# A change to a kernel

A Trainium2 kernel in raw Bass. Each change is traced through the code before it is run; then its result is given, and at the end why.

## The inputs

From the reference program:

~~~python
D_MODEL = 1024
BATCH = 1
SEQ = 256
DEPTH = 2
DEC_BATCH = 8
DEC_SEQ = 1
PAST_LEN = 256
PAGE_SIZE = 128
N_A_LAYERS = DEPTH // 2
N_B_LAYERS = DEPTH - N_A_LAYERS
N_DENSE = (DEPTH + 1) // 2
N_MOE = DEPTH // 2
GLA_HEADS = 4
GLA_KEY_DIM = D_MODEL // 2
GLA_VAL_DIM = D_MODEL
GLA_DK = GLA_KEY_DIM // GLA_HEADS
GLA_DV = GLA_VAL_DIM // GLA_HEADS
GLA_GATE_RANK = 16
GLA_GATE_NORM = 16.0
GLA_CHUNK = 64
GLA_IN_DIM = 2 * GLA_KEY_DIM + 2 * GLA_VAL_DIM + GLA_GATE_RANK
SB_HEADS = 16
SB_HEAD_DIM = D_MODEL // SB_HEADS
SB_QBLOCK = 128
SB_BIAS_INIT = -7.0
D_FF = 2816
N_EXPERTS = 8
TOP_K = 2
D_FF_EXPERT = 3584
EPS = 1e-6
kernel_name = "yoco_gla_stickbreaking_adaln_decoder_step"
~~~

The reference program's inputs, by name, type and shape:

~~~text
x_prompt: float32 [1, 256, 1024]
x_sample: float32 [8, 1, 1024]
cache_k: float32 [20, 128, 16, 64]
cache_v: float32 [20, 128, 16, 64]
state_gla: float32 [1, 8, 4, 128, 256]
page_table: int32 [8, 2]
c_prompt: float32 [1, 1024]
c_sample: float32 [8, 1024]
ada_w: float32 [2, 1024, 6144]
ada_b: float32 [2, 6144]
norm_mix: float32 [2, 1024]
norm_ffn: float32 [2, 1024]
gla_w_in: float32 [1, 1024, 3088]
gla_w_gate2: float32 [1, 16, 512]
gla_b_gate: float32 [1, 512]
gla_norm: float32 [1, 256]
gla_w_out: float32 [1, 1024, 1024]
kv_norm: float32 [1024]
kv_ada_w: float32 [1024, 2048]
kv_ada_b: float32 [2048]
kv_w: float32 [1024, 2048]
sb_w_q: float32 [1, 1024, 1024]
sb_b: float32 [1, 16]
sb_w_out: float32 [1, 1024, 1024]
ffn_w_gate_up: float32 [1, 1024, 5632]
ffn_w_down: float32 [1, 2816, 1024]
moe_w_router: float32 [1, 1024, 8]
moe_b_router: float32 [1, 8]
moe_w_gate_up: float32 [1, 8, 1024, 7168]
moe_w_down: float32 [1, 8, 3584, 1024]
final_norm: float32 [1024]
final_ada_w: float32 [1024, 2048]
final_ada_b: float32 [2048]
~~~

## The kernel

This version passes the check below. Parts that the changes do not touch are left out, as marked.

~~~python
from contextlib import ExitStack
import concourse.bass as bass
from concourse import mybir
ALU = mybir.AluOpType
ACT = mybir.ActivationFunctionType
AX = mybir.AxisListType
F32 = mybir.dt.float32
F32R = mybir.dt.float32r
U32 = mybir.dt.uint32
I32 = mybir.dt.int32
P = 128
D = 1024
KC = D // P
TP = 256
NB = 8
T = TP + NB
TT = 3
TOK = [P, P, NB]
NC9 = 1 + NB
STRIP = 32
STRIPS = P // STRIP
GH, DK, DV, C = 4, 128, 256, 64
NCH = TP // C
HALF = C // 2
GR = 16
SH, SD = 16, 64
PAGES = 2
FF, FE, NE = 2816, 3584, 8
FFC, FEC = FF // P, FE // P
DOWN_ROWS = -(-FFC // KC)
EPS = 1e-6
EXP_CAP = 43.0
S0 = 4
RING = 3
UNITS = 4
QUART = 1024
AHEAD = UNITS - 1
CAP = 128
TURN_ROWS_AT, SPLIT_ROWS_AT, GATE_ROWS_AT = 66, 70, 40
TILE = 4096
MIX0, FFN0, MIX1, KV, FFN1, FINAL = range(6)
IN_GLA, IN_GLA_OUT, IN_FFN, IN_Q, IN_KV, IN_SB_OUT = range(6)
IN_OF = {FFN0: IN_FFN, MIX1: IN_Q, KV: IN_KV}
SHORT, SHORT_IN = list(IN_OF), list(IN_OF.values())
LONG_NO = {MIX0: 0, FFN1: 1, FINAL: 2}
ROOT_NO = {MIX0: 0, FFN0: 1, MIX1: 2, FFN1: 3, FINAL: 4}
SHIFT = {MIX0: 0, FFN0: 24, KV: 96, MIX1: 48, FFN1: 72, FINAL: 112}
SCALE = {MIX0: 8, FFN0: 32, KV: 104, MIX1: 56, FFN1: 80, FINAL: 120}
GAIN = {MIX0: 0, FFN0: 16, KV: 32, MIX1: 8, FFN1: 24, FINAL: 40}
GATE = {MIX0: 16, FFN0: 40, MIX1: 64, FFN1: 88}
GLA_GAIN, GLA_BIAS, VEC_B = 48, 50, 54
ADA_ORDER = [*range(16), *range(24, 28), *range(16, 24), *range(28, 32)]
ADA_GROUPS = ((0, (0, 1)), (4, (2, 3)), (16, (4, 5)), (18, (4, 5)), (20, (6, 7)), (22, (6, 7)), (28, (2, 3)))
BEHIND_SUMS = {FFN0: 16, MIX1: 18, KV: 20}
ADA_STARTS = [start for start, _ in ADA_GROUPS]
ADA_BANKS = [[banks for start, banks in ADA_GROUPS if start <= i][-1][i % 2] for i in range(len(ADA_ORDER))]
ADA_NEEDED = {MIX0: 4, FFN0: 12, MIX1: 16, KV: 20, FFN1: 26, FINAL: 32}
STREAM = ([("ada", i) for i in range(4)] + [("gla_in", i) for i in range(6)] + [("ada", i) for i in range(4, 16)]
# ... lines 59 to 65 left out
TILE_AT = {k: n for n, k in enumerate(STREAM)}
STAYS = {("k_cache", 1): ("k_cache", 0), ("kv", 3): ("kv", 1)}
SLOT_AT, BEFORE = [], []
# ... lines 69 to 71 left out
BASE = SLOT_AT[-1] + 1
LAST_IN = [max(n for n, s in enumerate(SLOT_AT) if s == (BASE + j) % RING) for j in range(RING)]
PER_E = 21
WORK = 13 * 1024 + 96
WORK3 = WORK - 3 * P - SH
SPLIT = [t for t in STREAM if t[0] not in ("k_cache", "v_cache", "ada")]
UNIT_AT = {t: 4 * n for n, t in enumerate(SPLIT)}
LATE = [UNIT_AT[kind, 0] + m for kind in ("gla_in", "gla_out", "sb_out") for m in range(AHEAD)]
NU = 4 * len(SPLIT)
BLOCKS = ([("gla_in", i) for i in range(24)] + [("gla_out", i) for i in range(8)] + [("ffn_up", i) for i in range(44)]
          + [("ffn_down", i) for i in range(8)] + [("sb_q", i) for i in range(8)] + [("kv", i) for i in range(16)]
          + [("sb_out", i) for i in range(8)])
BLOCK_AT = {k: n for n, k in enumerate(BLOCKS)}
BY_ACT = ("gla_in", "kv", "sb_q")
NEVER = -1.0e30
Q_ROWS = 3
PAGES_DURING = {1: (0, 0), 2: (0, 1), 3: (1, 0), 4: (1, 1), 7: (0, 2), 8: (0, 3), 9: (1, 2), 10: (1, 3), 13: (0, 4),
                14: (0, 5), 15: (1, 4)}
PAGES_AFTER = ((1, 5), (0, 6), (0, 7), (1, 6), (1, 7))
ADA_DURING = {0: 22, 1: 23, 3: 24, 4: 25, 6: 26, 7: 27}
OWN_DURING = {2: 0, 3: 1, 5: 2, 6: 3}
TURNS = [(t, q) for q in range(4) for t in range(TT)]
TURN_AFTER = {5: 0, 6: 1, 7: 2, 9: 3, 10: 4, 11: 5, 13: 6, 14: 7, 15: 8}
def build(nc, A, O, cap=CAP):
    y_prompt, y_sample, k_prompt, v_prompt, gla_prompt, k_sample, v_sample, gla_sample = O
    ctx = ExitStack()
    with ctx:
        def sb(name, shape, dt=F32):
            return ctx.enter_context(nc.sbuf_tensor(name, shape, dt))
        def sem(name):
            return ctx.enter_context(nc.semaphore(name))
        ring = [sb(f"ring{i}", [P, TILE]) for i in range(RING)]
        x = sb("x", [P, KC, T])
        h = sb("h", [P, KC, T])
        w_hi = [sb(f"w_hi{i}", [P, QUART], F32R) for i in range(UNITS)]
        w_lo = [sb(f"w_lo{i}", [P, QUART], F32R) for i in range(UNITS)]
        mod = sb("mod", [P, P, NC9])
        gain = sb("gain", [P, 6, KC, NC9])
        vec_a = sb("vec_a", [P, P])
        vec_b = sb("vec_b", [P, VEC_B])
        rstd = sb("rstd", [P, T])
        ea = sb("ea", [P, GH, NB])
        top_i = sb("top_i", [P, TT, 8], U32)
        most = sb("most", [P, 1], I32)
        w_router = sb("w_router", [P, KC, NE])
        sb_bias = sb("sb_bias", [P, SH])
        router_bias = sb("router_bias", [P, NE])
        ident = sb("ident", [P, P])
        ones = sb("ones", [P, P])
        neg_after = sb("neg_after", [P, P])
        before = sb("before", [P, P])
        neg_ones = sb("neg_ones", [P, P])
        upto = sb("upto", [P, C])
        tiny = sb("tiny", [P, 1])
        of_sample = sb("of_sample", [P, NB])
        iota = sb("iota", [P, P])
        tmp8 = sb("tmp8", [P, KC, NB])
        c_pad = sb("c_pad", [P, KC, STRIP])
        ada_row = sb("ada_row", [P, 2, 512])
        psum = ctx.enter_context(nc.psum_tensor("psum", [P, 8 * 512], F32))
        pb = [psum[:, i * 512:(i + 1) * 512] for i in range(8)]
        stages = ctx.enter_context(ExitStack())
        def st_sb(stage, name, shape, dt=F32):
            return stage.enter_context(nc.sbuf_tensor(name, shape, dt))
        hh = st_sb(stages, "hh", [P, KC, T], F32R)
        hl = st_sb(stages, "hl", [P, KC, T], F32R)
        stage = ExitStack()
        big = st_sb(stage, "big", [P, 24, T])
        work = st_sb(stage, "work", [P, WORK])
        stage.close()
        def piece(at, shape, work=work):
            n = 1
            for s in shape[1:]:
                n *= s
            v = work[0:shape[0], at:at + n]
            if len(shape) == 3:
                v = v.rearrange("p (a b) -> p a b", a=shape[1])
            if len(shape) == 4:
                v = v.rearrange("p (a b c) -> p a b c", a=shape[1], b=shape[2])
            return v, at + n
        crow, at = piece(0, [NC9, D])
        csilu, at = piece(at, [NC9, D])
        at = 0
        la, at = piece(at, [P, GH, T])
        q_pad, _ = piece(0, [P, GH, NB * STRIP])
        t_abs, _ = piece(at, [P, GH, T])
        ke, _ = piece(at, [P, GH, TP])
        at += GH * T
        s0 = [piece(at + i * GH * DV, [P, GH, DV])[0] for i in range(S0)]
        cum, at = piece(at, [P, 32, HALF])
        qd, at = piece(at, [P, 32, HALF])
        kd, at = piece(at, [P, 32, HALF])
        qo, at = piece(at, [P, 16, HALF])
        ko, at = piece(at, [P, 16, HALF])
        qe, at = piece(at, [P, GH, TP])
        dec, at = piece(at, [P, 16])
        w_gate2, _ = piece(at, [GR, GH * DK])
        wr, _ = piece(at + GH * DK, [P, KC, GR])
        at += GH * DK + KC * GR
        rT, at = piece(at, [GR, T])
        ktok, at = piece(at, [P, 2, GH * DK])
        st, at = piece(at, [P, 8, C])
        state = []
        for i in range(2):
            v, at = piece(at, [P, GH, DV])
            state.append(v)
        k_rows, at = piece(at, [P, NB, DK])
        restart, _ = piece(at, [P, TP])
        rows_kv, at = piece(at, [P, 3 * P])
        ss_o, at = piece(at, [P, 2 * GH + 1])
        assert at <= WORK, at
        o_s, _ = piece(at - (2 * GH + 1) - 3 * P - NB * DK, [P, DV])
        flat = lambda v: v.rearrange("p a b -> p (a b)")
        state += [flat(big[:, 0:8, :])[:, i * GH * DV:(i + 1) * GH * DV].rearrange("p (g v) -> p g v", g=GH) for i in range(2)]
        o_tok = flat(big[:, 8:16, :])[:, 0:2 * D].rearrange("p (t d) -> p t d", t=2)
        vtok = flat(h[:])[:, 0:2 * D].rearrange("p (t d) -> p t d", t=2)
        xtok = big[:, :, :].rearrange("p a b -> p (a b)")[:, 0:TT * D].rearrange("p (t d) -> p t d", t=TT)
        stage = ExitStack()
        act_hi = st_sb(stage, "act_hi", [P, FFC, T], F32R)
        act_lo = st_sb(stage, "act_lo", [P, FFC, T], F32R)
        silu_a = st_sb(stage, "silu_a", [P, 2, T])
        act32 = st_sb(stage, "act32", [P, 2, T])
        zero_rows = st_sb(stage, "zero_rows", [P, D])
        stage.close()
        stage = ExitStack()
        kvq = st_sb(stage, "kvq", [P, 24, T])
        work3 = st_sb(stage, "work3", [P, WORK3])
        kvtok, at = piece(0, [P, TT, 2 * D], work3)
        q_row, at = piece(at, [P, D], work3)
        q_rows = [h[:].rearrange("p k t -> p (k t)")[:, i * D:(i + 1) * D] for i in range(2)] + [q_row]
        p_buf, at = piece(at, [P, 2, 2, 384], work3)
        l_buf, at = piece(at, [P, 2, 2, 384], work3)
        zs, at = piece(at, [P, PAGES, NB, STRIP], work3)
        ls, at = piece(at, [P, PAGES, NB, SH], work3)
        own_v, at = piece(at, [P, 8, SD], work3)
        qs_tok, at = piece(at, [NB, D], work3)
        own, at = piece(at, [P, 8], work3)
        sel_own, at = piece(at, [P, STRIPS], work3)
        rows_s = pb[4][:, TP:TP + KC * NB].rearrange("p (k b) -> p k b", b=NB)
        assert at <= WORK3, at
        never = st_sb(stage, "never", [P, P], F32R)
        ident_r = st_sb(stage, "ident_r", [P, P], F32R)
        sixty_fourth = st_sb(stage, "sixty_fourth", [P, P], F32R)
        bias_r = st_sb(stage, "bias_r", [P, SH], F32R)
        stage.close()
        q_scratch = nc.dram_tensor("q_scratch", [NB, D], F32)[:]
        routed = nc.dram_tensor("routed", [NE * T, D], F32)[:]
        expert_out = nc.dram_tensor("expert_out", [NE * CAP, D], F32)[:]
        expert_gated = nc.dram_tensor("expert_gated", [NE * CAP, D], F32)[:]
        last_rows = nc.dram_tensor("last_rows", [3, D], F32)[:]
        stages.close()
        stage = ExitStack()
        gate_tok = st_sb(stage, "gate_tok", [P, TT, NE])
        chosen = st_sb(stage, "chosen", [P, TT, NE])
        pos = st_sb(stage, "pos", [P, TT, NE])
        logit = st_sb(stage, "logit", [P, TT, NE])
        top = st_sb(stage, "top", [P, TT, 8])
        hit = st_sb(stage, "hit", [P, TT, NE])
        top_f = st_sb(stage, "top_f", [P, TT, 8])
        e2 = st_sb(stage, "e2", [P, 8])
        w1 = st_sb(stage, "w1", [P, 8])
        w2 = st_sb(stage, "w2", [P, 8])
        hit2 = st_sb(stage, "hit2", [P, TT, NE])
        slot_f = st_sb(stage, "slot_f", [P, TT, NE])
        slot_of_hit = st_sb(stage, "slot_of_hit", [P, 2, TT, NE])
        slot_sum = st_sb(stage, "slot_sum", [P, 2 * TT])
        row_of = st_sb(stage, "row_of", [P, 2 * TT], U32)
        row_back = st_sb(stage, "row_back", [P, 2 * TT], U32)
        lg8 = st_sb(stage, "lg8", [NE, T])
        h_tok = st_sb(stage, "h_tok", [P, TT, D])
        gathered = ExitStack()
        x_tok = st_sb(gathered, "x_tok", [P, 2, D])
        row_bc = st_sb(gathered, "row_bc", [P, 3, D])
        xe_rows = st_sb(gathered, "xe_rows", [CAP, D])
        xe_hi = st_sb(gathered, "xe_hi", [P, KC, CAP], F32R)
        xe_lo = st_sb(gathered, "xe_lo", [P, KC, CAP], F32R)
        at_hi = st_sb(gathered, "at_hi", [P, FEC, CAP], F32R)
        at_lo = st_sb(gathered, "at_lo", [P, FEC, CAP], F32R)
        silu_e = st_sb(gathered, "silu_e", [CAP, 512])
        act_e = st_sb(gathered, "act_e", [CAP, 512])
        y_e = st_sb(gathered, "y_e", [CAP, D])
        y_g = st_sb(gathered, "y_g", [CAP, D])
        gate_s = st_sb(gathered, "gate_s", [NB, 2, NB])
        square_sum = st_sb(gathered, "square_sum", [P, 2])
        squares_s = st_sb(gathered, "squares_s", [P, NB])
        gathered.close()
        last_kept = y_g[0:KC, 0:3 * P]
        back = [ring[0][:, t * 2 * D:(t + 1) * 2 * D].rearrange("p (c d) -> p c d", c=2) for t in range(2)]
        back.append(ring[1][:, 0:2 * D].rearrange("p (c d) -> p c d", c=2))
        gate_bc = st_sb(stage, "gate_bc", [P, NE, T])
        gateT = st_sb(stage, "gateT", [NE, T])
        silu_m = st_sb(stage, "silu_m", [P, 2, T])
        gated = st_sb(stage, "gated", [P, 2, T])
        act_m = st_sb(stage, "act_m", [P, FEC, T])
        stage.close()
        stage = ExitStack()
        ytok = st_sb(stage, "ytok", [P, TT, D])
        stage.close()
        def sel(b):
            return ident[0:NB, b:b + 1].to_broadcast([NB, P])
        S = {}
        def named(*names):
            for n in names:
                S[n] = sem(n)
        named("consts", "c_zero", "small_loaded", "c_loaded", "x_loaded", "vec_turned", "vec_kept",
              "c_silu", "c_turned", "c_kept",
              "x_turned", "x_kept", "hi_ready", "lo_ready", "unit_used", "ada_done", "ada_copied", "ada_turned",
              "ada_kept", "gains_ready", "squared", "ss_done", "ms_ready", "root_ready", "scaled", "h_ready", "hs_ready",
              "hh_ready", "hsh_ready", "hsl_ready", "hl_ready", "kept_act", "kept_dve", "silu_done", "act_step", "dve_step",
              "r_done", "r_kept", "out_gates", "gate_done", "log_sig", "args_ready", "exps_ready", "decayed",
              "scores_done", "scores_kept",
              "v_turned", "v_kept", "o_done", "o_scaled", "o_root", "o_rstd", "u_done", "state_ready", "kvs_turned", "kvs_kept", "k_rows_ready",
              "q_pad_ready", "outer_done", "o_turned", "o_gated", "o_hi", "os_scaled", "os_turned",
              "s_updated", *(f"s0_{what}{i}" for i in range(S0) for what in ("loaded", "stored")),
              "os_done", "state_stored", "act_ready", "act_hi_ready", "kv_turned",
              "kv_kept", "kv_stored", "qs_turned", "qs_kept", "q_stored", *(f"q_row{i}_loaded" for i in range(Q_ROWS)),
              "att_consts", "bias_ready", "z_s_ready",
              "prod0_ready", "prod1_ready", "z_done", "soft_ready",
              "l_ready", "rc_done", "p_exp", "pv_done", "abs_s", "soft_s", "l_s", "rcs_done", "args_s",
              "exps_s", "opv_done", "own_ready", "os_done_all", "os_hi", "os_lo", "logits_done",
              "gates_exp", "gates_exp_done", "gates_ready", "count_done", "most_ready", "h_tok_turned", "h_tok_kept",
              "lg_kept", "lg_turned", "routed_zero", "rows_placed", "rows_sent", "expert_rows",
              "last_sent", "last_spread", "y_e_sent", "y_back0", "y_back1", "y_back2",
              "xe_turned", "xe_hi_ready",
              "xe_lo_ready", "gate_up_kept", "e_silu", "turned", "at_hi_ready", "at_lo_ready", "y_e_kept",
              "down_part", "gateT_done", "gateT_kept", "gbc_done", "gbc_kept", "gate_half_done",
              "pair_done", "pair_silu", "pair_kept", "gated_ready", "down_done", "down_kept", "experts_done",
              "y_turned", "y_kept", "y_stored")
        for general, sparse in (("gateT_done", "once_turned"),
                             ("gateT_kept", "once_kept"),
                             ("gbc_done", "last_gains"),
                             ("gbc_kept", "y_kept_free"),
                             ("gate_half_done", "y_g_kept"),
                             ("pair_done", "x_final"),
                             ("pair_silu", "root_final"),
                             ("pair_kept", "y_final"),
                             ("gated_ready", "back_turned"),
                             ("down_done", "ss_s"),
                             ("down_kept", "sum_s"),
                             ("experts_done", "hs_final"),
                             ("y_turned", "root_s"),
                             ("y_kept", "hs_turned")):
            S[sparse] = S[general]
        loaded = [sem(f"ring_loaded{i}") for i in range(RING)]
        lands, count = [], [0] * RING
        for n, (kind, i) in enumerate(STREAM):
            count[SLOT_AT[n]] += 64 if kind in ("k_cache", "v_cache") else 32 if kind == "ffn_up" else 16
            lands.append(count[SLOT_AT[n]])
        LAND0 = list(count)
        def read_out(kind, i):
            if kind == "k_cache":
                return S["z_s_ready"], 2 * i + 2
            if kind == "v_cache":
                return S["opv_done"], STRIPS * (i + 1)
            if kind == "ada":
                return S["ada_done"], STRIPS * (i + 1)
            return S["lo_ready"], UNIT_AT[kind, i] + 4
        def quarter(raw, kind, j, ks=4):
            if kind == "up":
                return raw[:].rearrange("p (k c) -> p k c", c=512)[:, 2 * j:2 * j + 2, :]
            if kind == "down":
                return raw[:, j * D:(j + 1) * D].unsqueeze(1)
            if kind == "ffn_up":
                return raw[:].rearrange("p (k s c) -> p k s c", k=KC, s=2)[:, :, j % 2, j // 2 * P:(j // 2 + 1) * P]
            if kind == "ffn_down":
                return raw[:].rearrange("p (k c) -> p k c", k=KC)[:, 0:ks, j * P:(j + 1) * P]
            return raw[:].rearrange("p (k c) -> p k c", k=KC)[:, :, j * P:(j + 1) * P]
        def unit(v, kind, n, ks=4):
            k, c = {"up": (2, 512), "down": (1, D), "ffn_down": (ks, P)}.get(kind, (KC, P))
            return v[n % UNITS][:, 0:k * c].rearrange("p (k c) -> p k c", k=k)
        def chunks_of(kind, i):
            return min(KC, FFC - KC * (i % DOWN_ROWS)) if kind == "ffn_down" else 4
        empt, a_n, d_n = [], 0, 0
        for kind, i in BLOCKS:
            if kind in BY_ACT:
                a_n += 1
                empt.append(("kept_act", a_n))
            elif kind == "ffn_up":
                d_n += i % 2
                empt.append(("kept_dve", d_n + 1 - i % 2))
            else:
                d_n += 1
                empt.append(("kept_dve", d_n))
        block = ctx.enter_context(nc.Block())
        def slot(kind, i):
            return ring[SLOT_AT[TILE_AT[kind, i]]]
        def landed(eng, kind, i):
            n = TILE_AT[kind, i]
            eng.wait_ge(loaded[SLOT_AT[n]], lands[n])
        def expert_landed(eng, it, j):
            n = (BASE + j) % RING
            eng.wait_ge(loaded[n], it * (PER_E // RING * 16) + (LAND0[n] + 16 * (j // RING + 1)))
        def cols8(tile, n=512):
            return tile[:, 0:KC * n].rearrange("p (k c) -> p k c", k=KC)
        def rows(w, lo, n, c0=0, c1=D):
            return w[lo:lo + n * P, c0:c1].rearrange("(k p) c -> p k c", p=P)
        @block.sync
        def _(eng):
            eng.dma_start(crow[0:1, :], A["c_prompt"]).then_inc(S["c_loaded"], 16)
            eng.dma_start(crow[1:NC9, :], A["c_sample"]).then_inc(S["c_loaded"], 16)
            pages = {}
            for n, (kind, i) in enumerate(STREAM):
                dst, landing = ring[SLOT_AT[n]], loaded[SLOT_AT[n]]
                if kind == "ada" and 4 <= i < 4 + NB * PAGES:
                    b, page = (i - 4) // PAGES, (i - 4) % PAGES
                    pages[b, page] = eng.value_load(A["page_table"][b:b + 1, page:page + 1], min_val=0,
                                                    max_val=A["cache_k"].shape[0] - 1)
                if BEFORE[n] is not None:
                    eng.wait_ge(*read_out(*STREAM[BEFORE[n]]))
                if kind in ("k_cache", "v_cache"):
                    cache = A["cache_k" if kind == "k_cache" else "cache_v"].rearrange("n s h d -> n s (h d)")
                    for j in range(4):
                        b, page = 2 * i + j // 2, j % 2
                        eng.dma_start(dst[:, j * D:(j + 1) * D], cache[pages[b, page]]).then_inc(landing, 16)
                    continue
                c = i * 512
                if kind == "ada":
                    o = ADA_ORDER[i]
                    w, c = ((A["ada_w"][o // 12], (o % 12) * 512) if o < 24 else
                            (A["kv_ada_w"], (o - 24) * 512) if o < 28 else (A["final_ada_w"], (o - 28) * 512))
                    eng.dma_start(cols8(dst), rows(w, 0, KC, c, c + 512)).then_inc(landing, 16)
                elif kind == "ffn_up":
                    w = A["ffn_w_gate_up"][0].rearrange("(k p) (s c) -> p k s c", p=P, s=2)[:, :, :, i * 256:(i + 1) * 256]
                    d4 = dst[:].rearrange("p (k s c) -> p k s c", k=KC, s=2)
                    for s in range(2):
                        eng.dma_start(d4[:, :, s, :], w[:, :, s, :]).then_inc(landing, 16)
                elif kind == "ffn_down":
                    half, r = i // DOWN_ROWS, i % DOWN_ROWS
                    k = chunks_of(kind, i)
                    eng.dma_start(cols8(dst)[:, 0:k, :], rows(A["ffn_w_down"][0], r * D, k, half * 512,
                                                              half * 512 + 512)).then_inc(landing, 16)
                else:
                    w = {"gla_in": A["gla_w_in"][0], "gla_out": A["gla_w_out"][0], "kv": A["kv_w"],
                         "sb_q": A["sb_w_q"][0], "sb_out": A["sb_w_out"][0]}[kind]
                    eng.dma_start(cols8(dst), rows(w, 0, KC, c, c + 512)).then_inc(landing, 16)
            up, down = A["moe_w_gate_up"][0], A["moe_w_down"][0]
            def load(j, it):
                e, i = j // PER_E, j % PER_E
                dst = ring[(BASE + j) % RING]
                expert = it + e
                if i < 14:
                    c = (i % 2) * FE + (i // 2) * 512
                    src, to = up[expert, :, c:c + 512].rearrange("(k p) c -> p k c", p=P), cols8(dst)
                else:
                    lo = (i - 14) * 512
                    src = down[expert, lo:lo + 512, :].rearrange("(k p) c -> p k c", p=P)
                    to = dst[:].rearrange("p (k c) -> p k c", k=4)
                return to, src
            for j in range(RING):
                eng.wait_ge(*read_out(*STREAM[LAST_IN[j]]))
                to, src = load(j, 0)
                eng.dma_start(to, src).then_inc(loaded[(BASE + j) % RING], 16)
            with eng.Fori(0, NE - 1) as it:
                for j in range(RING, PER_E + RING):
                    to, src = load(j, it)
                    value = eng.snap(it * (4 * PER_E) + (NU + 4 * (j - RING) + 4))
                    eng.wait_ge(S["lo_ready"], value)
                    eng.dma_start(to, src).then_inc(loaded[(BASE + j) % RING], 16)
            for j in range(RING, PER_E):
                to, src = load(j, NE - 1)
                eng.wait_ge(S["lo_ready"], (NE - 1) * 4 * PER_E + NU + 4 * (j - RING) + 4)
                eng.dma_start(to, src).then_inc(loaded[(BASE + j) % RING], 16)
        @block.gpsimd
        def _(eng):
            eng.memset(ones[:], 1.0).then_inc(S["consts"], 1)
            eng.memset(ident[:], 0.0).then_inc(S["consts"], 1)
            eng.memset(neg_ones[:], -1.0).then_inc(S["consts"], 1)
            eng.wait_ge(S["consts"], 3)
            eng.affine_select(out=ident[:], in_=ident[:], compare_op=ALU.not_equal, fill=1.0, base=0,
                              pattern=[[-1, P]], channel_multiplier=1).then_inc(S["consts"], 1)
            eng.affine_select(out=neg_after[:], in_=neg_ones[:], compare_op=ALU.is_ge, fill=0.0, base=0,
                              pattern=[[-1, P]], channel_multiplier=1).then_inc(S["consts"], 1)
            eng.affine_select(out=before[:], in_=ones[:], compare_op=ALU.is_gt, fill=0.0, base=0,
                              pattern=[[1, P]], channel_multiplier=-1).then_inc(S["consts"], 1)
            for lo in (0, C):
                eng.wait_ge(S["consts"], 6 + lo // C)
# ... lines 448 to 516 left out
            def load_q(b):
                if b >= Q_ROWS:
                    eng.wait_ge(S["prod0_ready"], b - Q_ROWS + 1)
                    eng.wait_ge(S["prod1_ready"], b - Q_ROWS + 1)
                eng.dma_start(q_rows[b % Q_ROWS], q_scratch[b].partition_broadcast(P)).then_inc(S[f"q_row{b % Q_ROWS}_loaded"], 16)
# ... lines 522 to 531 left out
            eng.wait_ge(S["kv_kept"], 12)
            for t, outs in ((0, (k_prompt, v_prompt)), (1, (k_prompt, v_prompt)), (2, (k_sample, v_sample))):
                for s, o in enumerate(outs):
                    flat = o.rearrange("b s h d -> (b s) (h d)")
                    lo = t * P if t < 2 else 0
                    eng.dma_start(flat[lo:lo + TOK[t], :],
                                  kvtok[0:TOK[t], t, s * D:(s + 1) * D]).then_inc(S["kv_stored"], 16)
            def row_index(rows, t, c):
                return bass.IndirectOffsetOnAxis(rows[0:TOK[t], c * TT + t:c * TT + t + 1], 0)
            def expert_rows(e):
                eng.dma_start(xe_rows[:], routed[e * T:e * T + CAP, :]).then_inc(S["expert_rows"], 16)
# ... lines 543 to 548 left out
            busiest = eng.value_load(most[0:1, 0:1], min_val=0, max_val=T)
            with eng.If(busiest > cap):
                for t in range(TT):
                    eng.wait_ge(S["y_kept"], 2 * t + 2)
# ... lines 553 to 584 left out
        def _(eng):
# ... lines 586 to 598 left out
            def has_unit(n):
                eng.wait_ge(S["lo_ready"], n + 1)
            def ada_turn(i):
                eng.wait_ge(S["ada_copied"], i + 1)
                for j in range(4):
                    last = eng.transpose(pb[ADA_BANKS[i]][:, j * P:(j + 1) * P], ada_row[:, i % 2, j * P:(j + 1) * P], ident[:])
                last.then_inc(S["ada_turned"], 1)
# ... lines 606 to 631 left out
            def sum_squares(m):
                for k in range(KC):
                    eng.wait_ge(S["squared"], ROOT_NO[m] * KC + k + 1)
                    last = eng.matmul(pb[7][:, 0:T], ones[:], h[:, k, :], start=k == 0, stop=k == KC - 1)
                last.then_inc(S["ss_done"], 1)
            def free_bank(n):
                if n >= 4:
                    who, value = empt[n - 4]
                    eng.wait_ge(S[who], value)
            def three(to, wh, wl, ah, al, start, stop):
                eng.matmul(to, wh, ah, start=start, stop=False)
                eng.matmul(to, wh, al, start=False, stop=False)
                return eng.matmul(to, wl, ah, start=False, stop=stop)
# ... lines 645 to 661 left out
            def h_is_ready(m):
                eng.wait_ge(S["h_ready"], LONG_NO[m] * KC + KC)
                eng.wait_ge(S["hs_ready"], m + 1)
# ... lines 665 to 696 left out
            def turn_kv_s():
                eng.wait_ge(S["scores_kept"], 1)
                for g in range(GH):
                    to = pb[7][g * STRIP:(g + 1) * STRIP, :]
                    eng.matmul(to[:, 0:P], big[:, GH + g, T - STRIP:T], ident[:], start=True, stop=True)
                    for a in range(2):
                        last = eng.matmul(to[:, (a + 1) * P:(a + 2) * P], big[:, 8 + 2 * g + a, T - STRIP:T], ident[:], start=True, stop=True)
                last.then_inc(S["kvs_turned"], 1)
# ... lines 705 to 752 left out
            def turn_o(t):
                eng.wait_ge(S["o_scaled"], 2)
                if t == 1:
                    eng.wait_ge(S["o_gated"], 2)
                for k in range(KC):
                    last = eng.transpose(pb[6 + k % 2][:, k // 2 * P:(k // 2 + 1) * P], o_tok[:, t, k * P:(k + 1) * P], ident[:])
                last.then_inc(S["o_turned"], 1)
            AFTER_IN = {17: (turn_v, 0), 18: (scores_o,), 20: (turn_v, 1), 21: (turn_kv_s,), 22: (updates, 0), 23: (updates, 1)}
# ... lines 761 to 824 left out
            def behind_kv(i):
                if i == 0:
                    ada_turn(21)
                if i in TURN_AFTER:
                    if TURN_AFTER[i] == 0:
                        eng.wait_ge(S["ada_kept"], 22)
                    turn_kv(TURN_AFTER[i])
# ... lines 832 to 884 left out
            def own_rows(i, done):
                eng.wait_ge(S["own_ready"], i + 1)
                eng.wait_ge(S["hl_ready"], IN_SB_OUT * KC + done)
                for j in range(4):
                    last = eng.matmul(rows_s.rearrange("p (a j) b -> p a j b", a=2)[:, :, j, 2 * i:2 * i + 2],
                                      own_v.rearrange("p h d -> p (h d)")[:, j * P:(j + 1) * P],
                                      sel_own.rearrange("p (a o) -> p a o", a=2), start=True, stop=True, skip_group_check=True)
                last.then_inc(S["os_done_all"], 1)
# ... lines 893 to 895 left out
            G = SH // 2
# ... lines 897 to 927 left out
            def turn_h(i):
                t, a = i // 2, i % 2
                if i >= 2:
                    eng.wait_ge(S["h_tok_kept"], i - 1)
                for j in range(4):
                    last = eng.transpose(pb[6 + i % 2][0:TOK[t], j * P:(j + 1) * P], h[:, 4 * a + j, t * P:t * P + TOK[t]], ident[:])
                last.then_inc(S["h_tok_turned"], 1)
# ... lines 935 to 960 left out
            busiest = eng.value_load(most[0:1, 0:1], min_val=0, max_val=T)
            with eng.If(busiest > cap):
                for t in range(TT):
                    n = TOK[t]
# ... lines 965 to 1023 left out
                def turn_rows(done):
                    for a in range(2):
                        for k in range(4):
                            last = eng.transpose(pb[7 - 3 * a][:, k * CAP:(k + 1) * CAP], xe_rows[:, (4 * a + k) * P:(4 * a + k + 1) * P],
                                                 ident[:])
                        last.then_inc(S["xe_turned"], 1)
                def turn(p):
                    for j in range(4):
                        last = eng.transpose(pb[4 if p % 2 == 0 else 7][:, j * CAP:(j + 1) * CAP], act_e[:, j * P:(j + 1) * P],
                                             ident[:])
                    last.then_inc(S["turned"], 1)
# ... lines 1035 to 1087 left out
        def _(eng):
            steps = [0]
            def link(ins):
                steps[0] += 1
                ins.then_inc(S["act_step"], 1)
                eng.wait_ge(S["act_step"], steps[0])
            def split(m, late=False):
# ... lines 1095 to 1111 left out
            def ada_copy(i):
                eng.wait_ge(S["ada_done"], STRIPS * (i + 1))
                if i >= 2:
                    eng.wait_ge(S["ada_turned"], i - 1)
                eng.copy(ada_row[:, i % 2, :], pb[ADA_BANKS[i]]).then_inc(S["ada_copied"], 1)
            def first_splits(kind):
                for m in range(AHEAD):
                    split(UNIT_AT[kind, 0] + m, late=True)
            def ada(lo, hi, ends=False):
                for u in range(lo, hi):
                    i, j = u // 4, u % 4
                    if j == 0 and i not in ADA_STARTS:
                        ada_copy(i - 1)
                if ends:
                    ada_copy(hi // 4 - 1)
# ... lines 1127 to 1163 left out
            def block(kind, i):
                u = UNIT_AT[kind, i // 4] + i % 4
                split(u + AHEAD)
                eng.wait_ge(S["unit_used"], u + 1)
                return pb[BLOCK_AT[kind, i] % 4][:, 0:T]
            def split_during(kind, n_tiles, first=0):
                for u in range(4 * first, 4 * n_tiles):
                    split(UNIT_AT[kind, 0] + u + AHEAD)
# ... lines 1172 to 1190 left out
            def keep_v(t):
                eng.wait_ge(S["v_turned"], t + 1)
                eng.copy(vtok[:, t, 0:512], pb[4])
                eng.copy(vtok[:, t, 512:D], pb[5])
                eng.copy(ktok[:, t, :], pb[6]).then_inc(S["v_kept"], 1)
            for i in range(24):
# ... lines 1197 to 1203 left out
                if i < 4:
                    ins = eng.activation(big[:, i, :], got, ACT.Copy, scale=float(DK) ** -0.5)
                else:
                    ins = eng.copy(big[:, i, :], got)
                ins.then_inc(S["kept_act"], 1)
                if i in (18, 21):
                    keep_v(i // 20)
# ... lines 1211 to 1273 left out
            def keep_kv(i):
                t, q = TURNS[i]
                eng.wait_ge(S["kv_turned"], i + 1)
                eng.copy(kvtok[0:TOK[t], t, q * 512:(q + 1) * 512], pb[6 + i % 2][0:TOK[t], :]).then_inc(S["kv_kept"], 1)
# ... lines 1278 to 1285 left out
            def soft(g):
                eng.wait_ge(S["z_done"], g + 1)
                if g >= 2:
                    eng.wait_ge(S["rc_done"], g - 1)
                lg = l_buf[:, g % 2, :, :]
                link(eng.activation(lg, z_banks(g), ACT.Abs))
                link(eng.activation(lg, lg, ACT.Exp, scale=-1.0))
                eng.activation(lg, lg, ACT.Ln, bias=1.0).then_inc(S["soft_ready"], 1)
            G = SH // 2
# ... lines 1295 to 1332 left out
            busiest = eng.value_load(most[0:1, 0:1], min_val=0, max_val=T)
            with eng.If(busiest > cap):
                eng.wait_ge(S["gateT_done"], 1)
                eng.copy(gateT[:], pb[4][0:NE, 0:T]).then_inc(S["gateT_kept"], 1)
# ... lines 1337 to 1358 left out
                def keep_gathered(done):
                    for a in range(2):
                        eng.wait_ge(S["xe_turned"], done + (a + 1))
                        eng.copy(xe_hi[:, 4 * a:4 * a + 4, :],
                                 pb[7 - 3 * a].rearrange("p (k c) -> p k c", k=4)).then_inc(S["xe_hi_ready"], 1)
# ... lines 1364 to 1392 left out
                def root_of(t):
                    eng.wait_ge(S["x_final"], t + 1)
                    link(eng.activation(back[t][:, 0, :], x_tok[:, t, :], ACT.Square, accum_out=square_sum[:, t:t + 1]))
                    eng.activation(square_sum[:, t:t + 1], square_sum[:, t:t + 1], ACT.Sqrt, bias=tiny[:],
                                   scale=1.0 / D).then_inc(S["root_final"], 1)
                def put_out(t):
                    eng.wait_ge(S["y_final"], t + 1)
                    eng.dma_start(y_prompt[0, t * P:(t + 1) * P, :], x_tok[:, t, :]).then_inc(S["y_stored"], 16)
# ... lines 1401 to 1410 left out
        def _(eng):
            steps = [0]
            def link(ins):
                steps[0] += 1
                ins.then_inc(S["dve_step"], 1)
                eng.wait_ge(S["dve_step"], steps[0])
            def split(m, late=False):
                if m >= NU or m in LATE and not late:
                    return
                kind, i = SPLIT[m // 4]
                ks = chunks_of(kind, i)
                eng.wait_ge(S["hi_ready"], m + 1)
                eng.tensor_tensor(unit(w_lo, kind, m, ks), quarter(slot(kind, i), kind, m % 4, ks),
                                  unit(w_hi, kind, m, ks), ALU.subtract).then_inc(S["lo_ready"], 1)
            def first_splits(kind):
                for m in range(AHEAD):
                    split(UNIT_AT[kind, 0] + m, late=True)
# ... lines 1428 to 1431 left out
            def ada_add(i):
                o = ADA_ORDER[i]
                eng.wait_ge(S["ada_turned"], i + 1)
                to, got = mod[:, 4 * o:4 * o + 4, :], pb[ADA_BANKS[i]].rearrange("p (k g c) -> p k c g", k=4, c=STRIP)
                link(eng.tensor_reduce(to, got[:, :, 0:NC9, :], AX.X, ALU.add))
                eng.tensor_tensor(to, to, vec_a[:, 4 * o:4 * o + 4].unsqueeze(2).to_broadcast([P, 4, NC9]),
                                  ALU.add).then_inc(S["ada_kept"], 1)
            def ada(lo, hi, ends=False):
                for u in range(lo, hi):
                    i, j = u // 4, u % 4
                    if j == 3 and i not in ADA_STARTS:
                        ada_add(i - 1)
                if ends:
                    ada_add(hi // 4 - 1)
# ... lines 1446 to 1486 left out
            def low_parts(m):
                for k in range(KC):
                    eng.wait_ge(S["hh_ready"], m * KC + k + 1)
                    eng.tensor_tensor(hl[:, k, :], h[:, k, :], hh[:, k, :], ALU.subtract).then_inc(S["hl_ready"], 1)
            def split_during(kind, n_tiles, first=0):
                for u in range(4 * first, 4 * n_tiles):
                    split(UNIT_AT[kind, 0] + u + AHEAD)
            def add_to_x(got, k, gate, parted, value):
                xs, ts = x[:, k, TP:T], tmp8[:, k, :]
                eng.scalar_tensor_tensor(x[:, k, 0:TP], got[:, 0:TP], mod[:, gate + k, 0:1], x[:, k, 0:TP], ALU.mult, ALU.add)
                eng.tensor_tensor(ts, got[:, TP:T], mod[:, gate + k, 1:NC9], ALU.mult).then_inc(parted, 1)
                eng.wait_ge(parted, value)
                return eng.tensor_tensor(xs, xs, ts, ALU.add)
# ... lines 1500 to 1576 left out
            def update_s(b):
                eng.wait_ge(S[f"s0_loaded{b % S0}"], 16 * (b // S0 + 1))
                eng.wait_ge(S["outer_done"], STRIPS * (b + 1))
                s = s0[b % S0]
                for g in range(GH):
                    last = eng.scalar_tensor_tensor(s[:, g, :], s[:, g, :], ea[:, g, b:b + 1], pb[g % 2][:, g // 2 * DV:(g // 2 + 1) * DV],
                                                    ALU.mult, ALU.add)
                last.then_inc(S["s_updated"], 1)
# ... lines 1585 to 1592 left out
            def low_o(t):
                eng.wait_ge(S["o_hi"], t + 1)
                by_half = lambda v: v[:, :, t * P:(t + 1) * P]
                eng.tensor_tensor(by_half(hl), by_half(h), by_half(hh), ALU.subtract)
            def roots(n, lo, hi):
                eng.wait_ge(S["o_root"], n + 1)
                eng.reciprocal(ss_o[:, lo:hi], ss_o[:, lo:hi]).then_inc(S["o_rstd"], 1)
# ... lines 1600 to 1671 left out
            def page0_scores(b):
                if b % 2 == 0:
                    landed(eng, "k_cache", b // 2)
                eng.wait_ge(S[f"q_row{b % Q_ROWS}_loaded"], 16 * (b // Q_ROWS + 1))
                eng.tensor_tensor(page_of(b, 0), page_of(b, 0), q_rows[b % Q_ROWS], ALU.mult).then_inc(S["prod0_ready"], 1)
                eng.wait_ge(S["prod0_ready"], b + 1)
                eng.tensor_reduce(zs[:, 0, b, 0:SH], by_head(page_of(b, 0)), AX.X, ALU.add)
            def page1_scores(b):
                eng.wait_ge(S["prod1_ready"], b + 1)
                eng.tensor_reduce(zs[:, 1, b, 0:SH], by_head(page_of(b, 1)), AX.X, ALU.add).then_inc(S["z_s_ready"], 1)
# ... lines 1682 to 1690 left out
            G = SH // 2
            z_banks = lambda g: psum[:, 2 * (g % 2) * 512:(2 * (g % 2) + 2) * 512].rearrange("p (a c) -> p a c", a=2)[:, :, 0:384]
            def softplus(g):
                eng.wait_ge(S["soft_ready"], g + 1)
                lg = l_buf[:, g % 2, :, :]
                eng.scalar_tensor_tensor(lg, z_banks(g), 0.0, lg, ALU.max, ALU.add).then_inc(S["l_ready"], 1)
# ... lines 1697 to 1699 left out
            def own_values(i):
                eng.wait_ge(S["opv_done"], STRIPS * (i + 1))
                if i >= 1:
                    eng.wait_ge(S["os_done_all"], i)
                eng.tensor_tensor(own_v, pb[5].rearrange("p (h d) -> p h d", h=8),
                                  own.unsqueeze(2).to_broadcast([P, 8, SD]), ALU.mult).then_inc(S["own_ready"], 1)
# ... lines 1706 to 1714 left out
                if g == 0:
                    eng.wait_ge(S["z_s_ready"], NB)
                    link(eng.tensor_tensor(as_rows(z_of_s), as_rows(z_of_s), sb_bias[:].unsqueeze(1).to_broadcast([P, PAGES * NB, SH]),
                                           ALU.add))
                    eng.scalar_tensor_tensor(as_rows(ls), as_rows(z_of_s), -1.0, as_rows(z_of_s), ALU.mult, ALU.max).then_inc(S["abs_s"], 1)
                if g == 1:
                    eng.wait_ge(S["soft_s"], 1)
                    eng.scalar_tensor_tensor(as_rows(ls), as_rows(z_of_s), 0.0, as_rows(ls), ALU.max, ALU.add).then_inc(S["l_s"], 1)
                if g == 2:
                    eng.wait_ge(S["rcs_done"], 1)
                    eng.tensor_tensor(as_rows(z_of_s), as_rows(z_of_s), pb[5][:, 0:256].rearrange("p (r h) -> p r h", h=SH),
                                      ALU.add).then_inc(S["args_s"], 1)
                if g in OWN_DURING:
                    own_values(OWN_DURING[g])
            eng.wait_ge(S["os_hi"], 1)
            eng.tensor_tensor(hl[:, :, TP:T], rows_s, hh[:, :, TP:T], ALU.subtract).then_inc(S["os_lo"], 1)
            first_splits("sb_out")
            for i in range(8):
                add_block("sb_out", i, GATE[MIX1])
            ada(112, 116)
            norm(FFN1)
            eng.wait_ge(S["kv_stored"], 16 * 6)
            eng.memset(slot_f[:], 0.0)
            link(eng.memset(logit[:], 0.0))
            eng.wait_ge(S["lg_turned"], 1)
            for t in range(TT):
                n = TOK[t]
                last = eng.tensor_tensor(logit[0:n, t, :], pb[5][0:n, t * NE:(t + 1) * NE], router_bias[0:n, :], ALU.add)
            link(last)
            for t in range(TT):
                last = eng.max(top[:, t, :], logit[:, t, :])
            link(last)
            eng.tensor_tensor(e2[:, 0:TT], top[:, :, 1], top[:, :, 0], ALU.subtract).then_inc(S["gates_exp"], 1)
            for t in range(TT):
                last = eng.max_index(top_i[:, t, :], top[:, t, :], logit[:, t, :])
            link(last)
            link(eng.tensor_copy(top_f[:], top_i[:]))
            per_expert = lambda v: v.unsqueeze(2).to_broadcast([P, TT, NE])
            experts = iota[:, 0:NE].unsqueeze(1).to_broadcast([P, TT, NE])
            eng.tensor_tensor(hit[:], experts, per_expert(top_f[:, :, 0]), ALU.is_equal)
            link(eng.tensor_tensor(hit2[:], experts, per_expert(top_f[:, :, 1]), ALU.is_equal))
            eng.tensor_tensor(chosen[:], hit2[:], hit[:], ALU.add).then_inc(S["gates_ready"], 1)
            eng.wait_ge(S["gates_exp_done"], 1)
            link(eng.tensor_scalar(w1[:, 0:TT], e2[:, 0:TT], 1.0, None, ALU.add))
            link(eng.reciprocal(w1[:, 0:TT], w1[:, 0:TT]))
            link(eng.tensor_tensor(w2[:, 0:TT], e2[:, 0:TT], w1[:, 0:TT], ALU.mult))
            eng.wait_ge(S["gates_ready"], 1)
            eng.wait_ge(S["count_done"], 1)
            for t in range(TT):
                n = TOK[t]
                last = eng.scalar_tensor_tensor(slot_f[0:n, t, :], iota[0:n, 0:NE], float(T), pb[5][0:n, t * NE:(t + 1) * NE],
                                                ALU.mult, ALU.add)
            link(last)
            eng.tensor_tensor(slot_of_hit[:, 0, :, :], slot_f[:], hit[:], ALU.mult)
            link(eng.tensor_tensor(slot_of_hit[:, 1, :, :], slot_f[:], hit2[:], ALU.mult))
            link(eng.tensor_reduce(slot_sum[:], slot_of_hit[:].rearrange("p c t e -> p (c t) e"), AX.X, ALU.add))
            eng.tensor_copy(row_of[:], slot_sum[:]).then_inc(S["rows_placed"], 1)
            link(eng.tensor_reduce(w1[:, 7:8], pb[5][:, TT * NE:(TT + 1) * NE], AX.X, ALU.max))
            eng.tensor_copy(most[:], w1[:, 7:8]).then_inc(S["most_ready"], 1)
            eng.wait_ge(S["most_ready"], 1)
            eng.tensor_tensor(gate_tok[:], hit[:], per_expert(w1[:, 0:TT]), ALU.mult)
            link(eng.tensor_tensor(slot_of_hit[:, 0, :, :], hit2[:], per_expert(w2[:, 0:TT]), ALU.mult))
            eng.tensor_tensor(gate_tok[:], gate_tok[:], slot_of_hit[:, 0, :, :], ALU.add)
            link(eng.scalar_tensor_tensor(slot_f[:], experts, float(CAP - T), slot_f[:], ALU.mult, ALU.add))
            eng.tensor_tensor(slot_of_hit[:, 0, :, :], slot_f[:], hit[:], ALU.mult)
            link(eng.tensor_tensor(slot_of_hit[:, 1, :, :], slot_f[:], hit2[:], ALU.mult))
            link(eng.tensor_reduce(slot_sum[:], slot_of_hit[:].rearrange("p c t e -> p (c t) e"), AX.X, ALU.add))
            eng.tensor_copy(row_back[:], slot_sum[:])
            ada(116, 128, ends=True)
            busiest = eng.value_load(most[0:1, 0:1], min_val=0, max_val=T)
            with eng.If(busiest > cap):
                eng.nop().then_inc(S["down_kept"], 1)
                eng.wait_ge(S["gbc_kept"], NE)
                with eng.Fori(0, NE) as it:
                    for n in range(FEC):
                        eng.wait_ge(S["pair_done"], it * FEC + (n + 1))
                        eng.tensor_tensor(gated[:, n % 2, :], pb[2 * (n % 2) + 1][:, 0:T], gate_bc[:, it, :],
                                          ALU.mult).then_inc(S["gated_ready"], 1)
                        eng.wait_ge(S["gated_ready"], it * FEC + (n + 1))
                        eng.wait_ge(S["pair_silu"], it * FEC + (n + 1))
                        eng.tensor_tensor(act_m[:, n, :], silu_m[:, n % 2, :], gated[:, n % 2, :],
                                          ALU.mult).then_inc(S["pair_kept"], 1)
                        if n % 4 == 3:
                            eng.nop().then_inc(S["lo_ready"], 4)
                            eng.nop().then_inc(S["lo_ready"], 4)
                    for n in range(56):
                        eng.wait_ge(S["down_done"], it * 56 + (n + 1))
                        eng.wait_ge(S["down_kept"], it * 56 + (n + 1))
                        add_to_x(pb[n % 4], n % 8, GATE[FFN1], S["down_part"], it * 56 + (n + 1)).then_inc(S["down_kept"], 1)
                        if n % 8 == 7:
                            eng.nop().then_inc(S["lo_ready"], 4)
                eng.wait_ge(S["down_kept"], NE * 56 + 1)
                eng.nop().then_inc(S["experts_done"], 1)
                branched = steps[0]
                norm(FINAL)
            with eng.Else():
                steps[0] = branched
                eng.memset(pb[5], 0.0)
                eng.memset(pb[6], 0.0).then_inc(S["y_kept_free"], 2)
                eng.wait_ge(S["ada_kept"], ADA_NEEDED[FINAL])
                for c, w in enumerate((w1, w2)):
                    eng.tensor_scalar(gate_s[:, c, :], ident[0:NB, 0:NB], w[0:NB, 2:3], None, ALU.mult)
                eng.scalar_tensor_tensor(gain[:, FINAL, :, :], mod[:, SCALE[FINAL]:SCALE[FINAL] + KC, :], 1.0,
                                         vec_b[:, GAIN[FINAL]:GAIN[FINAL] + KC].unsqueeze(2).to_broadcast([P, KC, NC9]),
                                         ALU.add, ALU.mult).then_inc(S["last_gains"], 1)
                def keep_gathered(done):
                    for a in range(2):
                        eng.wait_ge(S["xe_hi_ready"], done + (a + 1))
                        eng.tensor_tensor(xe_lo[:, 4 * a:4 * a + 4, :], pb[7 - 3 * a].rearrange("p (k c) -> p k c", k=4),
                                          xe_hi[:, 4 * a:4 * a + 4, :], ALU.subtract).then_inc(S["xe_lo_ready"], 1)
                def gate_rows(lo, hi):
                    return eng.tensor_tensor(y_g[:, lo:hi], y_e[:, lo:hi], row_bc[:, 0, lo:hi], ALU.mult)
                keep_gathered(0)
                with eng.Fori(0, NE) as it:
                    for j in range(4 * PER_E):
                        n = NU + j
                        kind = "up" if j < 56 else "down"
                        eng.wait_ge(S["hi_ready"], it * (4 * PER_E) + (n + 1))
                        eng.tensor_tensor(unit(w_lo, kind, n), quarter(ring[(BASE + j // 4) % RING], kind, j % 4),
                                          unit(w_hi, kind, n), ALU.subtract).then_inc(S["lo_ready"], 1)
                        if j % 8 == 3 and 11 <= j <= 59:
                            p = (j - 11) // 8
                            eng.wait_ge(S["unit_used"], it * (4 * PER_E) + (NU + 8 * p + 8))
                            eng.wait_ge(S["e_silu"], it * 7 + (p + 1))
                            if p >= 1:
                                eng.wait_ge(S["turned"], it * 7 + p)
                            eng.tensor_tensor(act_e[:], silu_e[:], pb[2 * (p % 2) + 1], ALU.mult).then_inc(S["gate_up_kept"], 1)
                        if j % 8 == 7 and 15 <= j <= 63:
                            p = (j - 15) // 8
                            eng.wait_ge(S["at_hi_ready"], it * 7 + (p + 1))
                            eng.tensor_tensor(at_lo[:, 4 * p:4 * p + 4, :],
                                              pb[4 if p % 2 == 0 else 7].rearrange("p (k c) -> p k c", k=4),
                                              at_hi[:, 4 * p:4 * p + 4, :], ALU.subtract).then_inc(S["at_lo_ready"], 1)
                        if j == SPLIT_ROWS_AT:
                            keep_gathered(it * 2 + 2)
                        if j == GATE_ROWS_AT:
                            eng.wait_ge(S["last_spread"], 48)
                            eng.wait_ge(S["y_e_kept"], it + 1)
                            gate_rows(0, D).then_inc(S["y_g_kept"], 1)
                eng.wait_ge(S["y_e_kept"], NE + 1)
                gate_rows(0, D).then_inc(S["y_g_kept"], 1)
                for t in range(2):
                    eng.wait_ge(S[f"y_back{t}"], 32)
                    link(eng.scalar_tensor_tensor(x_tok[:, t, :], back[t][:, 0, :], w1[:, t:t + 1], x_tok[:, t, :], ALU.mult, ALU.add))
                    eng.scalar_tensor_tensor(x_tok[:, t, :], back[t][:, 1, :], w2[:, t:t + 1], x_tok[:, t, :],
                                             ALU.mult, ALU.add).then_inc(S["x_final"], 1)
                xs, hs = x[:, :, TP:T], h[:, :, TP:T]
                eng.wait_ge(S["back_turned"], 1)
                got = pb[4][:, 0:KC * NB].rearrange("p (k b) -> p k b", b=NB)
                link(eng.tensor_tensor(tmp8[:], got, mod[:, GATE[FFN1]:GATE[FFN1] + KC, 1:NC9], ALU.mult))
                link(eng.tensor_tensor(xs, xs, tmp8[:], ALU.add))
                link(eng.tensor_tensor(tmp8[:], xs, xs, ALU.mult))
                eng.tensor_reduce(squares_s[:], tmp8[:].rearrange("p k b -> p b k"), AX.X, ALU.add).then_inc(S["ss_s"], 1)
                def finish(t):
                    eng.wait_ge(S["root_final"], t + 1)
                    link(eng.reciprocal(square_sum[:, t:t + 1], square_sum[:, t:t + 1]))
                    link(eng.scalar_tensor_tensor(x_tok[:, t, :], x_tok[:, t, :], square_sum[:, t:t + 1], row_bc[:, 1, :],
                                                  ALU.mult, ALU.mult))
                    eng.tensor_tensor(x_tok[:, t, :], x_tok[:, t, :], row_bc[:, 2, :], ALU.add).then_inc(S["y_final"], 1)
                finish(0)
                eng.wait_ge(S["root_s"], 1)
                link(eng.reciprocal(squares_s[:], squares_s[:]))
                link(eng.tensor_tensor(hs, xs, squares_s[:].unsqueeze(1).to_broadcast([P, KC, NB]), ALU.mult))
                link(eng.tensor_tensor(hs, hs, gain[:, FINAL, :, 1:NC9], ALU.mult))
                eng.tensor_tensor(hs, hs, mod[:, SHIFT[FINAL]:SHIFT[FINAL] + KC, 1:NC9], ALU.add).then_inc(S["hs_final"], 1)
                finish(1)
_OUTS = [(1, TP, D), (NB, 1, D), (1, TP, SH, SD), (1, TP, SH, SD), (1, 1, GH, DK, DV), (NB, 1, SH, SD), (NB, 1, SH, SD),
         (1, NB, GH, DK, DV)]
def kernel(**inputs):
    import numpy as _np
    import concourse.bacc as _bacc
    from concourse import mybir as _mybir
    from concourse.bass_utils import run_bass_kernel_spmd as _run
    nc = _bacc.Bacc("TRN2", target_bir_lowering=False, num_devices=1)
    arrays, ins = {}, {}
    for name in inputs:
        a = _np.ascontiguousarray(inputs[name])
        arrays[f"in_{name}"] = a
        ins[name] = nc.dram_tensor(f"in_{name}", a.shape, _mybir.dt.from_np(a.dtype), kind="ExternalInput").ap()
    outs = [nc.dram_tensor(f"out_{i}", s, F32, kind="ExternalOutput").ap() for i, s in enumerate(_OUTS)]
    build(nc, ins, outs)
    r = _run(nc, [arrays], core_ids=[0])
    return tuple(r.results[0][f"out_{i}"] for i in range(len(_OUTS)))
~~~

## The check

Each version is built for the chip and then run in the instruction-level simulator with its race detector on. The run must end, and the outputs must be finite and agree with the reference within bounds. A version can fail by a data race, a semaphore race, a deadlock, NaN or inf, wrong values, a read of memory that it has not written, or a refusal by the build. The simulator fills memory that was never written with NaN and refuses most reads of bytes that still belong to an earlier tile.

## Change 1, to the kernel above

~~~diff
--- before.py
+++ after.py
@@ -1892,6 +1892,6 @@
         arrays[f"in_{name}"] = a
         ins[name] = nc.dram_tensor(f"in_{name}", a.shape, _mybir.dt.from_np(a.dtype), kind="ExternalInput").ap()
     outs = [nc.dram_tensor(f"out_{i}", s, F32, kind="ExternalOutput").ap() for i, s in enumerate(_OUTS)]
-    build(nc, ins, outs)
+    build(nc, ins, outs, cap=64)
     r = _run(nc, [arrays], core_ids=[0])
     return tuple(r.results[0][f"out_{i}"] for i in range(len(_OUTS)))
~~~

### Trace

1. The diff has one hunk. In `kernel`, `build(nc, ins, outs)` becomes `build(nc, ins, outs, cap=64)`. The parameter defaults to `cap=CAP`, which is 128. No buffer, bank, semaphore name or shape is edited directly.

2. Who reads `cap`? The printed reads are `with eng.If(busiest > cap):` on gpsimd, the tensor queue, the scalar queue and the vector queue. Buffers use the module constant instead: `xe_rows [CAP, D]`, `expert_out [NE * CAP, D]`, `float(CAP - T)`. So row indices stay as they were, and only the branch threshold moves. All four engines compare the same `most[0:1, 0:1]` with the same number, so no engine can take a different side.

3. Which side is taken? There are T = 264 tokens, two experts each, hence 528 choices over 8 experts. The mean is 66, so the busiest expert has at least 66, which exceeds 64. The If branch is certain on any input. At 128 the Else may have been the one exercised. The question is therefore whether the general branch is correct.

4. Could the weight loads on the sync queue starve, since it has no branch? It waits for `lo_ready >= it*84 + NU + 4*(j-3) + 4`. In the If, the vector engine adds 4 twice at `n % 4 == 3`: 28 pairs give 7 × 8 = 56. The down loop adds 4 at `n % 8 == 7`: 56 trips give 7 × 4 = 28. The sum is 84 = 4 × PER_E. The first trip frees tiles 0 and 1 after pair 3, which is four 128-column chunks of one gate tile and one up tile. The last down tile of an expert brings the count to NU + 84(it+1). The counts match.

5. Those increments sit on `eng.nop()`, and the Trainium skill's PSUM page warns that a nop's increment is no completion signal for engine work before it. What do they protect? They release ring tiles, whose reader is the matmul. The queue already passed `wait_ge(S["pair_done"], it*28+n+1)` or `down_done` before each nop, and the vector engine does not read the ring here. The warning does not bite on these lines.

6. `down_kept`: one nop gives 1; add n waits for `it*56+n+1` and increments. Expert 0, n=0 needs 1 and has it; n=55 needs 56; expert 7, n=55 needs 448. The end waits for 449 = NE*56+1. `down_part` counts it*56+n+1 inside `add_to_x`, so `tmp8` is ordered too. No stall appears.

7. Is `act_m` overwritten while the down matmuls read it? Expert it+1's first write follows all 56 `down_done` waits of expert it in the same queue. `gated` is waited on through `gated_ready` before its reader, and `silu_m` through `pair_silu`.

8. Aliased semaphores such as `gateT_done`/`once_turned` and `y_kept`/`hs_turned` are shared across the branches. Only one branch runs, so the Else increment `then_inc(S["y_kept_free"], 2)` never joins `gbc_kept`. For `dve_step`, `branched = steps[0]` is taken before `norm(FINAL)`, with no `link` earlier in the If, so the If's links continue from the true count.

9. Memory: `gate_bc` through `act_m` overlay `gathered`, and also the earlier `kvq` and `kvtok`. Counting from `hh`, `act_m` covers roughly 28 to 58 KB, while `kvtok` starts at 16896 + 25344 = 42240. The vector queue waits for `kv_stored` 96 before its router work. A row load into `xe_rows` issued before the branch would overlap `act_m`; lines 543 to 548 are left out, and the printed text only defines `expert_rows` there.

10. `gate_tok` feeds the general branch. It is written by `hit * w1`, then added to after a `link`, and further linked instructions follow before the If. Which semaphore the transposes wait on lies in left-out lines. The vector engine's opening nop on `down_kept` comes after later linked work, so a wait on it would follow those writes.

11. Numerically the general branch runs every expert on all 264 tokens and multiplies by `gate_bc`; unchosen experts have gate 0 from `hit` and `hit2`. The result equals the sparse sum up to rounding, with no capacity limit.

12. Weighing: the change forces a complete second route whose printed counts agree. The riskiest new access is the write of `act_m` over `kvtok`, closed by `eng.wait_ge(S["kv_stored"], 16 * 6)`. The residual risk is a hidden-line race in the dense branch, steps 9 and 10. The forecast is a pass.

Verdict before the run: it passes the check (chance of passing: 77 in 100).

### Result

The version failed with a data race.

~~~text
RaceCondition: Single-core race (core 0)
WRITE(ytok) without proper synchronization with prior op READ(row_of) that updates rows_sent to 16, but this WRITE only waited on rows_sent >= 0.
Prior Instruction I-891 :  PL DMACopy out=[dt.float32@routed_set:[[1024, 2112], [1, 1024]]] in=[dt.float32@h_tok_set:[[3072, 128], [1, 1024]], dt.uint32@row_of_set:[[6, 128], [1, 1]], R[Pool_last_index_889]] queue=qPoolDynamic mode=Copy oob_is_err=True cce_op=AluOpType.bypass single_packet=False ant_dge_precooked=False  update:S[rows_sent]+=16
Current Instruction I-8894 : ACT TensorCopy wait:S[y_turned]>=1 out=[dt.float32@ytok_set:[[3072, 128], [1, 512]]] in=[dt.float32@psum_set+2048:[[4096, 128], [1, 512]]]  update:S[y_kept]++1
~~~

## Trying a fix

The scalar queue's first `ytok` write, I-8894, waited only for `y_turned` >= 1; its knowledge of `rows_sent` is 0. Pool DMA I-891, which raises `rows_sent` to 16, reads `row_of` as its index and `h_tok` as its data. `ytok` opens a stage at the base where `gate_tok` opened one, and its 12288 bytes cover `row_of` and most of `h_tok`. `cap=64` forces the If, since 528 choices over 8 experts put the busiest at 66 or more. In the If, nothing before that write waits for these DMAs. A repair by a wait has to order all of them first: `row_index` names 2 columns for each of 3 tiles, likely 6 DMAs, or 96. A wait on gpsimd alone would not order the scalar queue, the printed `y_kept` producer.

~~~diff
--- before.py
+++ after.py
@@ -1333,4 +1333,5 @@
             busiest = eng.value_load(most[0:1, 0:1], min_val=0, max_val=T)
             with eng.If(busiest > cap):
+                eng.wait_ge(S["rows_sent"], 16 * 2 * TT)
                 eng.wait_ge(S["gateT_done"], 1)
                 eng.copy(gateT[:], pb[4][0:NE, 0:T]).then_inc(S["gateT_kept"], 1)
~~~

Every later scalar write in the If, `ytok` included, now follows the completed reads of `row_of` and `h_tok`. The count 16 * 2 * TT = 96 rests on six scatters being issued before gpsimd's branch, in left-out lines; fewer would deadlock. The expert loops ran before I-8894 without a report, so a hidden second race could sit only in the last turns, stores or value comparison. That leaves a pass likely. Chance of passing: 86 in 100.

The patched version passed the check.

The pass bears out the count of 96 and that all the scatters finish, which the try inferred from `row_index` because the sends are left out. The patch cures the fault, though the patched version was not run on a chip. It waits at the branch's entry, earlier than the `ytok` write needs. "the printed `y_kept` producer": no printed scalar line raises `y_kept`; the message shows it.

## Why change 1 failed

The deciding rule comes from the message: a write must be ordered after a DMA's read of the same bytes, here by a wait on that DMA's completion semaphore. For the chip, the Trainium skill's DMA page says that only the full semaphore count means a DMA is done. The order is missing on a chip too, but the scatter belongs to the routing and the write to the final output, after the experts, so whether the two would ever meet is unclear and not run.

The layout was the same before the change. Likely `busiest` was at most 128, so the If, and with it the reported write, did not run.

The trace in hindsight. The place no step visited is `ytok = st_sb(stage, "ytok", [P, TT, D])`, opened after a `stage.close()`. Step 9 compared the overlay from `gate_bc` to `act_m` with `kvtok`, raised the row load into `xe_rows`, and went no further. It never asked whose bytes the branch's own output tile takes.

Adding up the printed shapes shows it: seven tiles of 96 bytes, three of 32, `hit2` and `slot_f` at 96 each, `slot_of_hit` 192 and `slot_sum` 24 put `row_of` at 1176 bytes, unpadded, well inside `ytok`. In the failing version no printed line of the If waits on `rows_sent`.

The `kv_stored` wait that step 12 cites is real but guards other bytes. Step 12 was wrong to call the write of `act_m` over `kvtok` the riskiest new access, and it left the residual risk to steps 9 and 10, neither of which names the bytes of this race. Step 9's other worry, a row load into `xe_rows` over `act_m`, has the same overlap in the patched version, whose run reported nothing.

To carry over. When a change makes a previously untaken branch run, list every tile that the branch writes, work out whose bytes each tile's stage reuses, and look for an order, by a wait in the writing queue or one passed on from another queue, after every earlier access that may still be open on those bytes. For a DMA that order can start from its completion semaphore, as here, and its offset tile is one of the tiles that it reads.
